# A change to a kernel

A Trainium2 kernel in raw Bass. Each change is traced through the code before it is run; then its result is given, and at the end why.

## The inputs

From the reference program:

~~~python
D_MODEL = 2048
BATCH = 1
SEQ = 512
DEPTH = 1
MIX_W = D_MODEL
ATT_W = MIX_W // 2
HEAD_DIM = 128
N_ATT_HEADS = ATT_W // HEAD_DIM
CONV_W = MIX_W // 4
CONV_TAPS = 3
POOL_W = MIX_W - ATT_W - CONV_W
POOL_WINDOWS = (2, 4, 8, 16)
POOL_GROUP = POOL_W // len(POOL_WINDOWS)
Q_BLOCK = 128
LN_EPS = 1e-5
DEEPNORM_ALPHA = (2 * DEPTH) ** 0.25
DEEPNORM_BETA = (8 * DEPTH) ** -0.25
IN_WIDTHS = (ATT_W, ATT_W, ATT_W, ATT_W, N_ATT_HEADS,
             CONV_W, CONV_W, CONV_W, CONV_W, POOL_W, POOL_W)
IN_W = sum(IN_WIDTHS)
IN_SPLITS = tuple(sum(IN_WIDTHS[:i + 1]) for i in range(len(IN_WIDTHS) - 1))
CHUNK = 64
D_MIX = D_MODEL
ATTN_WIDTH = D_MIX // 2
SSD_WIDTH = D_MIX - ATTN_WIDTH
ATTN_HEAD_DIM = 128
ATTN_Q_HEADS = ATTN_WIDTH // ATTN_HEAD_DIM
ATTN_KV_HEADS = 2
ROPE_THETA = 500000.0
ROPE_PARTIAL_DIV = 4
IDX_HEADS = 16
IDX_HEAD_DIM = 64
IDX_TOPK_MAX = 256
SSD_HEAD_DIM = 64
SSD_HEADS = SSD_WIDTH // SSD_HEAD_DIM
SSD_GROUPS = 4
SSD_STATE = 128
SSD_CONV = 4
def setup_inputs(seed=0):
    out = dict(first_inputs(seed))
    for name, value in second_inputs(seed + 1).items():
        if name != "x":
            out[name + "_2"] = value
    return out
def setup_inputs(seed=0):
    import zlib
    import numpy as np
    out = dict(_drawn_inputs(seed))
    spreads = {}
    factors = {'pool_scale': 4.027, 'conv_b_2': 8.0, 'd_skip_2': 2.692, 'ln_b_2': 5.569}
    for name, (base, spread) in spreads.items():
        noise = np.random.default_rng([zlib.crc32(name.encode()), seed]).standard_normal(out[name].shape)
        drawn = base * np.exp(spread * noise) if base else spread * noise
        out[name] = __import__('jax').numpy.asarray(drawn.astype(out[name].dtype))
    for name, factor in factors.items():
        out[name] = (out[name] * factor).astype(out[name].dtype)
    return out
~~~

## The kernel

This version passes the check below. Parts that the changes do not touch are left out, as marked.

~~~python
from contextlib import ExitStack, contextmanager
import concourse.bass as bass
from concourse import mybir
import numpy as np
P = 128
S = 512
D = 2048
QB = S // P
KT = D // P
UNIT = 1024
UK = UNIT // P
HEADS = 8
SSD_HEADS = 16
GROUPS = 4
# ... lines 15 to 19 left out
BIG = 1e30
# ... lines 21 to 28 left out
T_IDX = T_SSD + 6 * GROUPS
# ... lines 30 to 39 left out
PC = {}
# ... lines 41 to 45 left out
class Steps:
    def __init__(self, eng, sem):
        self.eng, self.sem, self.n, self.off = eng, sem, 0, 0
    def __call__(self, ins):
        ins.then_inc(self.sem, 1)
# ... lines 51 to 61 left out
def at(i, n=1):
    return bass.ds(i, n)
def tile_at(first, n, i=0, per=0):
    return (first + n) // 2 + i * (per // 2), (first + n) % 2
BACK_ORDER = [list(range(12)) + [15, 14, 13, 12], list(range(8, 16)) + list(range(8))]
def block_kernel(nc, x_t, x_rows, w_fg, stream, params, pool_w, ln1, ln2, rope_idx, rope_qk, out):
    fp32, fp32r = mybir.dt.float32, mybir.dt.float32r
# ... lines 69 to 74 stand in the diff
        def sem(name):
            return ctx.enter_context(nc.semaphore(name))
        planes_hi = sb("planes_hi", [P, KT, S], fp32r)
# ... lines 78 to 82 left out
        kT = sb("kT", [P, 2, S])
        vN = sb("vN", [P, 2, QB, P])
        qT = sb("qT", [P, S])
        vT = sb("vT", [P, S])
        gT = sb("gT", [P, S])
        gate = sb("gate", [P, S])
        tmp = sb("tmp", [P, S])
        padded = sb("padded", [P, 16 + S])
        bias = sb("bias", [P, QB, S])
        probs = sb("probs", [P, QB, S])
        probsT = sb("probsT", [P, QB, S])
        wide = sb("wide", [P, D])
        rope_q = sb("rope_q", [P, 2, S])
        ident = sb("ident", [P, P])
        upper = sb("upper", [P, P])
        last_row = sb("last_row", [P, P])
        ones = sb("ones", [P, P])
        par = sb("par", [P, NPAR])
        cumT = sb("cumT", [SSD_HEADS, S])
        cumN = sb("cumN", [P, QB, 16])
# ... lines 103 to 114 left out
        ea = sb("ea", [SSD_HEADS, 1])
        sqrt_table = sb("sqrt_table", [P, 1])
        causal = rope_q[:, 1, :]
        cum_row = rope_q[0:SSD_HEADS, 0, :]
        poolw = probsT[:, 0, :].rearrange("p (g d) -> p g d", g=4)
        gamma = probsT[:, :, :].rearrange("p a b -> p (a b)")
        beta = wide[:, :]
        gamma1 = [kT[:, 0, :], kT[:, 1, :], rope_q[:, 0, :], rope_q[:, 1, :]]
        beta1 = [vN[:, 0, :, :].rearrange("p j n -> p (j n)"), vN[:, 1, :, :].rearrange("p j n -> p (j n)"), qT, vT]
        xdt = wide[:, 0:1024].rearrange("p (c f) -> p c f", c=QB)
        states = wide[:, 1024:2048].rearrange("p (c f) -> p c f", c=QB)
        resid = [bias, probs]
        fg_raw = vN[:, 0, 0, :].rearrange("p (k c) -> p k c", k=KT)
# ... lines 128 to 130 left out
        def row(r):
            return feats[:, 4 * r:4 * r + 4, :].rearrange("p a b -> p (a b)")
        def half_row(r, i):
            return row(r)[:, HALF * i:HALF * i + HALF]
        rope_i = feats[:, 6:8, :]
# ... lines 136 to 143 stand in the diff
        banks = [ctx.enter_context(nc.psum_tensor(f"bank{i}", [P, S], fp32)) for i in range(8)]
        ACC, B, O, M = banks[0:2], banks[2:6], banks[6], banks[7]
        SETS = [B, [ACC[1], ACC[0], O, M]]
        BACK_SETS = [SETS, SETS[::-1]]
        TURNED = [B, B, [O, M, B[0], B[1]], [B[2], B[3], O, M]]
        SCORES = [[B[1], B[2], B[3]], [B[0], O, M]]
        raw_loaded = [sem(f"raw_loaded{s}") for s in range(4)]
        hi_ready, lo_ready, unit_used = sem("hi_ready"), sem("lo_ready"), sem("unit_used")
        acc_taken = sem("acc_taken")
# ... lines 153 to 156 left out
        rope_i_loaded, rope_q_loaded = sem("rope_i_loaded"), sem("rope_q_loaded")
        consts, waits_passed = sem("consts"), sem("waits_passed")
        plane_hi, planes_ready = sem("plane_hi"), sem("planes_ready")
        act_steps, dve_steps, pool_steps = sem("act_steps"), sem("dve_steps"), sem("pool_steps")
# ... lines 161 to 171 left out
        var_ready, root_ready, rstd_ready = sem("var_ready"), sem("root_ready"), sem("rstd_ready")
        rows_scaled, rows_normed = sem("rows_scaled"), sem("rows_normed")
        rest_normed, rows_summed = sem("rest_normed"), sem("rows_summed")
# ... lines 175 to 180 stand in the diff
        relu_done = sem("relu_done")
        keys_found, keys_taken = sem("keys_found"), sem("keys_taken")
# ... lines 183 to 189 stand in the diff
            def load(m, s):
                sp.dma_start(raw[:, s, :], stream[at(4 * m + s - 2), :, :].rearrange("u p n -> p (u n)"))\
                    .then_inc(raw_loaded[s], 16)
# ... lines 193 to 215 left out
        def _(pool):
            step = Steps(pool, pool_steps)
            def select(ap, op, fill, base, pattern, mult):
                step(nc.gpsimd.affine_select(out=ap, in_=ap, compare_op=op, fill=fill, base=base,
                                             pattern=pattern, channel_multiplier=mult))
            nc.gpsimd.memset(w_hi[:, 0:2, :].bitcast(fp32), 0.0).then_inc(fg_zeroed, 1)
            step(nc.gpsimd.memset(ident[:, :], 0.0))
# ... lines 223 to 230 stand in the diff
            nc.gpsimd.memset(ones[:, :], 1.0).then_inc(consts, 1)
            def low_part(m, s):
# ... lines 233 to 248 left out
        def _(pe):
            def mm(o, a, b, start=True, stop=True):
                return nc.tensor.matmul(o, a, b, start=start, stop=stop)
            def turn(o, a):
                k = a.shape[0]
                return nc.tensor.transpose(o, a, ident[0:k, 0:k])
            def project_first():
                pe.wait_ge(first_ready, 2)
                for e in range(KT):
# ... lines 258 to 262 left out
                    mm(M[:, :], fg_w[:, e, :], planes_hi[:, e, :], e == 0, False)
                    fg_last = mm(M[:, :], fg_w[:, e, :], planes_lo[:, e, :], False, e == KT - 1)
                    if k == UK - 1:
                        fg_last.then_inc(unit_used, 1)
                    mm(ACC[1][:, :], hi, planes_hi[:, e, :], e == 0, False)
                    mm(ACC[1][:, :], hi, planes_lo[:, e, :], False, False)
                    last = mm(ACC[1][:, :], lo, planes_hi[:, e, :], False, e == KT - 1)
                last.then_inc(unit_used, 2)
            def project(tile, acc_before, planes_cut=None, between=None):
# ... lines 272 to 274 left out
                for u in range(2):
                    s = 2 * p + u
                    pe.wait_ge(lo_ready, 4 * m + s - 3)
                    for k in range(UK):
# ... lines 279 to 282 left out
                        mm(ACC[p][:, :], hi, planes_hi[:, e, :], e == 0, False)
                        mm(ACC[p][:, :], hi, planes_lo[:, e, :], False, False)
                        last = mm(ACC[p][:, :], lo, planes_hi[:, e, :], False, e == KT - 1)
# ... lines 286 to 288 left out
            def project_half(tile, half, acc_before=None):
# ... lines 290 to 292 left out
                tokens = slice(256 * half, 256 * half + 256)
                for u in range(2):
# ... lines 295 to 297 left out
                    for k in range(UK):
# ... lines 299 to 302 left out
                        mm(ACC[p][:, tokens], hi, planes_hi[:, e, tokens], e == 0, False)
                        mm(ACC[p][:, tokens], hi, planes_lo[:, e, tokens], False, False)
                        last = mm(ACC[p][:, tokens], lo, planes_hi[:, e, tokens], False, e == KT - 1)
                    if half == 1:
                        last.then_inc(unit_used, 1)
            def head_scores(g):
                for i in range(QB):
                    n = P * (i + 1)
                    mm(B[i][:, 0:n], qT[:, P * i:n], kT[:, g, 0:n]).then_inc(scores_done, 1)
# ... lines 312 to 326 left out
            def turn_and_spread(h):
# ... lines 328 to 332 left out
                mm(O[:, :], ones[0:HEADS, :], cum_row[0:HEADS, :]).then_inc(cum_spread, 1)
# ... lines 334 to 371 left out
            def pool_window(g):
                pe.wait_ge(pool_in, 4 - g)
                mm(O[:, :], poolw[:, g, :], tmp[:, :]).then_inc(pool_done, 1)
# ... lines 375 to 379 left out
            def back_products(blk, db, n, s, k, r):
                e, rows, o = BACK_ORDER[blk][n], slice(P * r, P * r + P), BACK_SETS[blk][db % 2][r][:, :]
                hi, lo = w_hi[:, s, S * k:S * k + S], w_lo[:, s, S * k:S * k + S]
                mm(o, planes_hi[:, e, rows], hi, n == 0, False)
                mm(o, planes_hi[:, e, rows], lo, False, False)
                return mm(o, planes_lo[:, e, rows], hi, False, n == KT - 1)
# ... lines 386 to 441 left out
            turn_rows(3)
            project_half(tile_at(T_MISC, 0), 1)
            project_half(tile_at(T_SSD, 0), 1)
            def prepare():
                pe.wait_ge(prep_turn, 5)
                srcs = [cumT[:, :]] + [probs[0:SSD_HEADS, k, :] for k in range(4)]
                for k, src in enumerate(srcs):
                    for i in range(QB):
                        c = 64 * k + 16 * i
                        last = turn(M[:, c:c + 16], src[:, P * i:P * i + P])
                last.then_inc(prep_turned, 1)
            def spread_decay():
                pe.wait_ge(prep_ready, 1)
                mm(O[:, 0:64], last_row[:, :], ecumN[:, :, :].rearrange("p c h -> p (c h)")).then_inc(decay_spread, 1)
            def idx_scores(t):
                pe.wait_ge(idx_roped, t + 1)
                for i in range(1, QB):
                    n = P * (i + 1)
                    if t:
                        pe.wait_ge(relu_done, 6 * (t - 1) + 2 * i)
# ... lines 462 to 468 stand in the diff
            def ssd_turn(g):
                xbc = XBC[g % 2]
                pe.wait_ge(silu_done, 6 * g + 4)
                for c in range(QB):
                    chunk = slice(P * c, P * c + P)
                    last = mm(B[0][:, chunk], xbc[:, 0, chunk], xbc[:, 1, chunk])
# ... lines 475 to 481 stand in the diff
                    last.then_inc(ssd_mm, 1)
            def ssd_states(g):
                pe.wait_ge(ssd_vec, VEC_STEPS * g + 3)
                for c in range(QB - 1):
# ... lines 486 to 498 stand in the diff
                    if c:
# ... lines 500 to 508 stand in the diff
                    ssd_tile(6 * it)
                if g >= 1:
                    ssd_squares(g - 1)
                if g >= 0:
                    ssd_turn(g)
                ssd_tile(6 * it + 1)
                if g < 0:
# ... lines 516 to 535 stand in the diff
                    ssd_head(g, 3)
            project(tile_at(T_IDX, 6), T_IDX + 6 - SK - 1)
            ssd_squares(GROUPS - 1)
# ... lines 539 to 547 left out
            turn_v(O, feats[:, 2, :])
            turn_v(M, feats[:, 3, :])
# ... lines 550 to 567 left out
            project_back(1, T_BACK2, {1: lambda: head_turn(a), 3: lambda: head_pv(a, 1, B[0])}, {})
        @block.scalar
        def _(act):
            step = Steps(act, act_steps)
            def signal(ins, s, value):
                ins.then_inc(s, 1)
                act.wait_ge(s, value)
            def round_first(u, value):
                act.wait_ge(raw_loaded[2 + u], 16)
                signal(nc.scalar.activation(w_hi[:, 2 + u, :], raw[:, 2 + u, :], ACT.Copy), first_hi, value)
# ... lines 578 to 586 left out
            def take(tile, dst, count):
                m, p = tile
                act.wait_ge(unit_used, 4 * m + 2 * p + 2)
                signal(nc.scalar.activation(dst, ACC[p][:, :], ACT.Copy), acc_taken, count)
            def exp_gate(count):
                signal(nc.scalar.activation(gate[:, :], gT[:, :], ACT.Exp, scale=-1.0), gate_exp, count)
            def head_exps(a):
                for i in range(QB):
                    n = P * (i + 1)
                    act.wait_ge(logits_ready, 4 * a + i + 1)
                    signal(nc.scalar.activation(probs[:, i, 0:n], probs[:, i, 0:n], ACT.Exp, bias=nmax[:, i:i + 1],
                                                scale=-1.0, accum_out=rowsum[:, i:i + 1]),
                           probs_ready, 4 * a + i + 1)
            def cut_hi(k, value):
                signal(nc.scalar.activation(planes_hi[:, k, :], feats[:, k, :], ACT.Copy), plane_hi, value)
# ... lines 602 to 618 left out
            signal(nc.scalar.activation(xs, M[0:HEADS, :], ACT.Identity,
                                        bias=par[0:HEADS, PC["b_f"]:PC["b_f"] + 1]), acc_taken, 1)
# ... lines 621 to 668 left out
            def back_and_norm(blk, first, rows_in, after_cut):
# ... lines 670 to 687 left out
                if blk:
                    for db in range(4):
                        cols = slice(S * db, S * db + S)
                        act.dma_start(gamma1[db][:, :], ln1[0:1, cols].to_broadcast([P, S])).then_inc(ln1_loaded[db], 16)
                        act.dma_start(beta1[db][:, :], ln1[1:2, cols].to_broadcast([P, S])).then_inc(ln1_loaded[db], 16)
                    act.dma_start(gamma, ln2[0:1, :].to_broadcast([P, D])).then_inc(ln_loaded, 16)
                    act.dma_start(beta, ln2[1:2, :].to_broadcast([P, D])).then_inc(ln_loaded, 16)
# ... lines 695 to 701 left out
                step(nc.scalar.activation(sqrt_table[:, :], ones[:, 0:1], ACT.Sqrt))
                def root(r):
                    n = 4 * blk + r + 1
                    act.wait_ge(var_ready, n)
                    signal(nc.scalar.activation(rstd[:, r, 0:1], mv[:, r, 1:2], ACT.Sqrt, bias=EPS), root_ready, n)
                def scale_rows(r, part):
                    n = 4 * blk + r + 1
                    act.wait_ge(rstd_ready, n)
                    signal(nc.scalar.activation(part, part, ACT.Identity, bias=rstd[:, r, 1:2], scale=rstd[:, r, 0:1]),
                           rows_scaled, n)
                def store_rows(r):
                    for i, ready, value in ((1, rest_normed, 2 * r + 1), (0, rows_normed, r + 1),
                                            (2, rest_normed, 2 * r + 2)):
                        act.wait_ge(ready, value)
                        act.dma_start(out[P * r:P * r + P, NORM_CUTS[r][i]:NORM_CUTS[r][i + 1]], norm_part(r, i))\
                            .then_inc(rows_stored, 16)
                def cut_turned(r):
                    for b in range(4):
                        n, bank = 4 * r + b + 1, TURNED[r][b]
                        if b < 2:
                            act.wait_ge(rows_turned, n)
                            for k in range(4):
                                cols, e = bank[:, P * k:P * k + P], 4 * b + k
                                ins = nc.scalar.activation(cols, cols, ACT.Identity,
                                                           bias=par[:, PC["ln1_b"] + e:PC["ln1_b"] + e + 1],
                                                           scale=par[:, PC["ln1_g"] + e:PC["ln1_g"] + e + 1])
                            signal(ins, act_scaled, 2 * r + b + 1)
# ... lines 729 to 733 left out
                def store_z(r):
                    act.wait_ge(rest_scaled, r + 1)
                    act.dma_start(h_rows[P * r:P * r + P, :], row(r)).then_inc(rows_stored, 16)
# ... lines 737 to 758 left out
                            store_rows(r - 1)
                    store_rows(QB - 1)
# ... lines 761 to 767 stand in the diff
            act.wait_ge(prep_turn, 1)
            step(nc.scalar.activation(ea[:, :], par[0:SSD_HEADS, PC["a_log"]:PC["a_log"] + 1], ACT.Exp))
            step(nc.scalar.activation(R[1], R[1], ACT.Exp))
            signal(nc.scalar.activation(R[1], R[1], ACT.Ln, bias=1.0), prep_turn, 2)
# ... lines 772 to 781 stand in the diff
                    if k == 0:
                        act.wait_ge(feat_done, 16 + 2 * (it - 1))
# ... lines 784 to 791 left out
                else:
                    if it >= 2:
                        act.wait_ge(feat_done, 16 + 2 * (it - 1))
                    src = Z[it % 2][k - 4]
                    if it == 1:
                        act.wait_ge(rows_stored, STORED[0])
                    take(t, src, T_SSD - SK + n + 1)
                if n:
# ... lines 800 to 812 stand in the diff
                for i in range(1, QB):
                    for half in range(2):
# ... lines 815 to 821 left out
            for it in range(GROUPS + 1):
                for k in range(6):
# ... lines 824 to 826 left out
                        act.dma_start(rope_i, rope_idx).then_inc(rope_i_loaded, 16)
                    if it and 1 <= k <= 4:
# ... lines 829 to 834 stand in the diff
            t = tile_at(T_IDX, 7)
            turn_round(t)
# ... lines 837 to 839 left out
            for k, dst in enumerate((kT[:, 0, :], kT[:, 1, :], feats[:, 2, :], feats[:, 3, :])):
                t = tile_at(T_KV, k)
                turn_round(t)
                take(t, dst, T_KV - SK + k + 1)
# ... lines 844 to 846 left out
            take(t, tmp[:, :], T_HEAD2 - SK + 1)
            for g, src in ((0, O), (1, M)):
                act.wait_ge(v_turned, HEADS + 1 + g)
                signal(nc.scalar.activation(vN[:, g, :, :].rearrange("p j n -> p (j n)"), src[:, :], ACT.Copy),
# ... lines 851 to 853 left out
            take(t, gT[:, :], T_HEAD2 - SK + 2)
            exp_gate(17)
            with step.loop(1, HEADS, 0) as h:
# ... lines 857 to 860 left out
                take(t, tmp[:, :], T_HEAD2 - SK + 2 * h + 1)
                t = tile_at(T_HEAD2, 1, h, 2)
                turn_round(t)
                act.wait_ge(feat_done, 16 + 2 * GROUPS + h)
                take(t, gT[:, :], T_HEAD2 - SK + 2 * h + 2)
# ... lines 866 to 868 left out
        def _(dve):
            V = nc.vector
            step = Steps(dve, dve_steps)
            def signal(ins, s, value):
                ins.then_inc(s, 1)
                dve.wait_ge(s, value)
            def stt(o, a, scalar, b, op0, op1):
                return V.scalar_tensor_tensor(out=o, in0=a, scalar=scalar, in1=b, op0=op0, op1=op1)
            def waited():
                dve.sem_inc(waits_passed, 1)
            def col(name, i=0):
                return par[:, at(PC[name] + i)]
            def sigmoid(g):
                step(V.tensor_scalar(g, g, 1.0, None, ADD))
                step(V.reciprocal(g, g))
            def cut_lo(k, value):
                dve.wait_ge(plane_hi, value)
                signal(V.tensor_sub(planes_lo[:, k, :], feats[:, k, :], planes_hi[:, k, :].bitcast(fp32)),
                       planes_ready, value)
# ... lines 888 to 890 left out
            def pick_cum_row(a):
                signal(V.tensor_scalar(cum_row[0:HEADS, :], cumT[0:HEADS, :], ident[0:HEADS, at(a)], None, MULT),
                       cum_row_ready, a + 1)
            def logit_bias(a):
                dve.wait_ge(cum_spread, a + 1)
                for i in range(QB):
                    n = P * (i + 1)
                    step(stt(bias[:, i, 0:n], O[:, 0:n], cumN[:, i, at(a)], causal[:, S - n:S], SUB, ADD))
            def head_softmax(a):
                for i in range(QB):
                    n = P * (i + 1)
                    dve.wait_ge(scores_done, 4 * a + i + 1)
                    step(stt(probs[:, i, 0:n], B[i][:, 0:n], -SCALE, bias[:, i, 0:n], MULT, ADD))
                    signal(V.tensor_reduce(nmax[:, i:i + 1], probs[:, i, 0:n], AX, MIN), logits_ready, 4 * a + i + 1)
            def head_gate(count):
                dve.wait_ge(gate_exp, count)
                sigmoid(gate[:, :])
                step(V.tensor_mul(gate[:, :], gate[:, :], gT[:, :]))
# ... lines 909 to 915 left out
            def head_take_turned(a):
                dve.wait_ge(probs_turned, a + 1)
                for j in range(QB):
                    ins = V.tensor_copy(probsT[:, j, P * j:S], B[j][:, P * j:S])
# ... lines 920 to 930 left out
            def first_low(u, value):
                dve.wait_ge(first_hi, value)
# ... lines 933 to 993 left out
            for n, g in enumerate((3, 2, 1, 0)):
# ... lines 995 to 1000 left out
                for lev in range(g + 1):
                    dst = bufs[lev % 2]
# ... lines 1003 to 1014 left out
            def back_and_norm(blk, first):
# ... lines 1016 to 1025 left out
                def norm_rows(r):
# ... lines 1027 to 1029 left out
                    for i in (1, 2):
                        part = norm_part(r, i)
                        signal(stt(part, part, rstd[:, r, 0:1], beta[:, NORM_CUTS[r][i]:NORM_CUTS[r][i + 1]], MULT, ADD),
# ... lines 1033 to 1040 left out
                def scale_rest(r):
                    part = half_row(r, 1)
                    signal(V.tensor_scalar(part, part, rstd[:, r, 0:1], rstd[:, r, 1:2], MULT, ADD), rest_scaled, r + 1)
                def scale_turned(r):
                    for b in (2, 3):
                        dve.wait_ge(rows_turned, 4 * r + b + 1)
                        for k in range(4):
                            cols, e = TURNED[r][b][:, P * k:P * k + P], 4 * b + k
                            ins = V.tensor_scalar(cols, cols, col("ln1_g", e), col("ln1_b", e), MULT, ADD)
                        signal(ins, bank_scaled, 2 * r + b - 1)
# ... lines 1051 to 1058 left out
                def finish_resid(db):
                    dve.wait_ge(resid_loaded[db % 2], 16 * (2 * blk + db // 2 + 1))
                    if blk:
                        x = resid[db % 2][:, :, :]
                        dve.wait_ge(ln1_loaded[db], 32)
                        step(V.tensor_mul(x, x, gamma1[db][:, :].unsqueeze(1).to_broadcast([P, QB, S])))
                        step(V.tensor_add(x, x, beta1[db][:, :].unsqueeze(1).to_broadcast([P, QB, S])))
# ... lines 1066 to 1100 left out
            def rope(dst, src, lanes, table, mask, ins_signal, value, scratch):
# ... lines 1102 to 1104 left out
                step(V.tensor_mul(dst[0:lanes, :], src[0:lanes, :], table[0:lanes, 0, :]))
                ins = V.tensor_add(dst[0:lanes, :], dst[0:lanes, :], scratch[0:lanes, :])
                if ins_signal is None:
                    step(ins)
                else:
                    signal(ins, ins_signal, value)
            swap8 = [i + 8 if i < 8 else i - 8 if i < 16 else i for i in range(32)]
            swap16 = [(i + 16) % 32 for i in range(32)]
            R = [probs[0:SSD_HEADS, k, :] for k in range(4)]
            dve.wait_ge(acc_taken, T_MISC - SK + 1)
            step(V.tensor_copy(R[0], gT[64:80, :]))
            step(V.tensor_scalar(R[0], R[0], par[0:SSD_HEADS, PC["dt_bias"]:PC["dt_bias"] + 1], None, ADD))
            signal(stt(R[1], R[0], -1.0, R[0], MULT, MIN), prep_turn, 1)
            step(V.tensor_copy(R[3], gT[96:112, :]))
            step(V.tensor_scalar(R[3], R[3], W_IDX_SCALE, None, MULT))
            step(V.tensor_copy(k_idx[0:64, :], gT[0:64, :]))
            step(V.memset(R[2], 1.0))
            dve.wait_ge(prep_turn, 2)
            step(stt(R[0], R[0], 0.0, R[1], MAX, ADD))
            step(V.tensor_scalar(R[1], R[0], ea[:, 0:1], -1.0, MULT, MULT))
            for c in range(QB):
                chunk = slice(P * c, P * c + P)
                step(V.tensor_tensor_scan(cumT[:, chunk], R[2][:, chunk], R[1][:, chunk], 0.0, MULT, ADD))
            for c in range(QB):
                chunk, end = slice(P * c, P * c + P), P * c + P - 1
                ins = V.tensor_scalar(R[1][:, chunk], cumT[:, chunk], -1.0, cumT[:, end:end + 1], MULT, ADD)
                if c < QB - 1:
                    step(ins)
                else:
                    signal(ins, prep_turn, 3)
            dve.wait_ge(prep_turn, 4)
            signal(V.tensor_mul(R[1], R[1], R[0]), prep_turn, 5)
            dve.wait_ge(prep_turned, 1)
            for k, dst in enumerate((cumN, dtN, wN, ecumN, widxN)):
                ins = V.tensor_copy(dst[:, :, :], M[:, 64 * k:64 * k + 64].rearrange("p (c h) -> p c h", c=QB))
                if k < 4:
                    step(ins)
                else:
                    signal(ins, prep_ready, 1)
            def take_decay():
                dve.wait_ge(decay_spread, 1)
                step(V.tensor_copy(chunk_decay[:, :, :], O[:, 0:64].rearrange("p (c h) -> p c h", c=QB)))
            def silu_tile(n):
                it, k = divmod(n, 6)
                dve.wait_ge(acc_taken, T_SSD - SK + n + 1)
                if it == GROUPS:
                    rope(QI[k], QI[k], P, rope_i, swap8, idx_roped, k + 1, padded[:, 16:16 + S])
                    return
                if k < 4:
                    dst = XBC[it % 2][:, k, :]
                    ch = 4 * it + k
                    step(V.tensor_scalar(dst, padded[:, 16:16 + S], col("conv_w2", 4 * ch + 3), col("conv_b2", ch), MULT, ADD))
                    for c in (2, 1, 0):
                        ins = stt(dst, padded[:, 13 + c:13 + c + S], col("conv_w2", 4 * ch + c), dst, MULT, ADD)
                        if c:
                            step(ins)
                        else:
                            signal(ins, conv_done, 4 * it + k + 1)
                else:
                    dst = Z[it % 2][k - 4]
                dve.wait_ge(silu_exp, n + 1)
                sigmoid(gate[:, :])
                signal(V.tensor_mul(dst, dst, gate[:, :]), silu_done, n + 1)
            def ssd_rows(g):
                mm0, vv0 = MM_STEPS * g, VEC_STEPS * g
                dve.wait_ge(ssd_mm, mm0 + 2)
                signal(V.tensor_copy(vT[:, :], B[3][:, :]), ssd_vec, vv0 + 1)
                for t, src in ((0, O), (1, M)):
                    dve.wait_ge(ssd_mm, mm0 + 3 + t)
                    for col_of, dst in ((dtN, xdt), (wN, states)):
                        for h in range(2):
                            d = dst[:, :, P * t + 64 * h:P * t + 64 * h + 64]
                            x = src[:, :].rearrange("p (c f) -> p c f", c=QB)[:, :, 64 * h:64 * h + 64]
                            ins = V.tensor_mul(d, x, col_of[:, :, at(4 * g + 2 * t + h)].to_broadcast([P, QB, 64]))
                            if col_of is wN and h:
# ... lines 1180 to 1199 stand in the diff
                dve.wait_ge(ssd_mm, MM_STEPS * g + 5)
                step(V.tensor_copy(states[:, 1, :], B[3][:, 0:256]))
                for c in (1, 2):
                    new, old = states[:, c + 1, :], states[:, c, :]
                    dec = chunk_decay[:, c, at(4 * g, 4)].unsqueeze(2).to_broadcast([P, 4, 64])
                    step(V.tensor_mul(new.rearrange("p (h f) -> p h f", h=4), old.rearrange("p (h f) -> p h f", h=4), dec))
                    ins = V.tensor_add(new, new, (B[3][:, 256:512] if c == 1 else O[:, 0:256]))
# ... lines 1207 to 1226 stand in the diff
            for it in range(GROUPS + 1):
                g = it - 1
                if it >= 2:
                    ssd_gated(it - 2)
                if it >= 1:
                    silu_tile(6 * it - 1)
                if it >= 2:
# ... lines 1234 to 1254 stand in the diff
                    step(V.tensor_copy(k_idx[64:128, :], k_idx[0:64, :]))
                silu_tile(6 * it + 2)
# ... lines 1257 to 1272 stand in the diff
            ssd_normed(GROUPS - 1)
            def sum_scores(t):
                for i in range(1, QB):
                    for half in range(2):
# ... lines 1277 to 1280 left out
                        if t == 0 and half == 0:
                            ins = V.tensor_scalar(bias[:, i, 0:w], relu, wi, None, MULT)
                        else:
                            ins = stt(bias[:, i, 0:w], relu, wi, bias[:, i, 0:w], MULT, ADD)
                        signal(ins, idx_summed, n)
# ... lines 1286 to 1292 left out
            for i in range(1, QB):
                step(V.memset(bias[0:64, i, P * i + 64:P * i + P], INADMISSIBLE))
            for r in range(TOPK // 8):
                for i in range(1, QB):
# ... lines 1297 to 1299 left out
                    V.max(top8[:, i, :], bias[:, i, 0:n]).then_inc(keys_found, 1)
                for i in range(1, QB):
                    n = P * (i + 1)
                    dve.wait_ge(keys_found, 3 * r + i)
                    V.match_replace(bias[:, i, 0:n], top8[:, i, :], bias[:, i, 0:n], TAKEN).then_inc(keys_taken, 1)
            dve.wait_ge(keys_taken, 3 * (TOPK // 8))
            for i in range(1, QB):
                n = P * (i + 1)
                step(V.tensor_scalar(bias[:, i, 0:n], bias[:, i, 0:n], TAKEN, BIG, ALU.not_equal, MULT))
            step(V.memset(bias[:, 0, 0:P], 0.0))
            step(V.memset(bias[0:64, 0, 64:P], BIG))
            dve.wait_ge(rope_q_loaded, 16)
            dve.wait_ge(acc_taken, T_KV - SK + 2)
            rope(kT[:, 0, :], kT[:, 0, :], P, rope_q, swap16, None, 0, padded[:, 16:16 + S])
            rope(kT[:, 1, :], kT[:, 1, :], P, rope_q, swap16, k_roped, 1, padded[:, 16:16 + S])
            def rope_head(h):
                dve.wait_ge(acc_taken, T_HEAD2 - SK + 2 * h + 1)
                rope(qT, tmp, P, rope_q, swap16, q_roped, h + 1, padded[:, 16:16 + S])
# ... lines 1318 to 1336 left out
            head_finish(a, HEADS - 1, 32, B[0])
            cut_back(1, 9, KT)
            back_and_norm(1, T_BACK2)
def rope_table(rows, cols):
    rot = cols // 4
# ... lines 1342 to 1346 left out
    table = np.zeros((rows, cols, 2, S), f32)
# ... lines 1348 to 1423 left out
~~~

## The check

Each version is built for the chip and then run in the instruction-level simulator with its race detector on. The run must end, and the outputs must be finite and agree with the reference within bounds. A version can fail by a data race, a semaphore race, a deadlock, NaN or inf, wrong values, a read of memory that it has not written, or a refusal by the build. The simulator fills memory that was never written with NaN and refuses most reads of bytes that still belong to an earlier tile. The race detector takes semaphore waits and drains, with what follows from them, as order. Queue order serves between TensorE's matmuls and transposes, except in the row-tile case below; on another engine it does not order a compute instruction's write after an earlier compute instruction's read, whatever the distance. It also counts as data races, when nothing orders them, two engines on one PSUM bank and 32-partition quadrant, reads included; two matmuls from different row tiles of one tiling mode into one bank and quadrant; and two Pool instructions in which different Q7 cores both read or both write the same 16 partitions, the cores being counted from each operand's start partition. A wait on an engine's compute instruction covers its earlier compute instructions. Most reads of SBUF or PSUM bytes last written under another tensor's name are refused, padding included.

## Change 1, to the kernel above

~~~diff
--- before.py
+++ after.py
@@ -69,6 +69,7 @@
     ACT, ALU, AX = mybir.ActivationFunctionType, mybir.AluOpType, mybir.AxisListType.X
     MULT, ADD, SUB, MIN, MAX = ALU.mult, ALU.add, ALU.subtract, ALU.min, ALU.max
     h_rows = nc.dram_tensor("h_rows", [S, D], fp32, kind="Internal").ap()
+    decay_dram = nc.dram_tensor("decay_dram", [2 * SSD_HEADS, S], fp32, kind="Internal").ap()
     with ExitStack() as ctx:
         def sb(name, shape, dt=fp32):
             return ctx.enter_context(nc.sbuf_tensor(name, shape, dt))
@@ -136,8 +137,9 @@
         k_idx = vN[:, 1, :, :].rearrange("p j n -> p (j n)")
         XBC = [probs, feats]
         Z = [[probsT[:, 0, :], probsT[:, 1, :]], [feats[:, 4, :], feats[:, 5, :]]]
-        LB = [tmp[:, :], probsT[:, 2, :]]
-        EB = [probsT[:, 3, :], qT[:, :]]
+        LB = [rope_q[:, 0, :], rope_q[:, 1, :], vN[:, 0, :, :].rearrange("p j n -> p (j n)"), probsT[:, 2, :]]
+        EB = [probsT[:, 3, :], qT[:, :], kT[:, 0, :], kT[:, 1, :]]
+        SQ = [tmp[:, :], probsT[:, 2, :]]
         QI = [probs[:, 0, :], probs[:, 1, :], probs[:, 2, :], probs[:, 3, :], probsT[:, 0, :], probsT[:, 1, :],
               feats[:, 0, :], feats[:, 1, :]]
         RELU = [[tmp, qT, vT], [gT, probsT[:, 2, :], probsT[:, 3, :]]]
@@ -175,6 +177,7 @@
         rows_turned, rows_stored = sem("rows_turned"), sem("rows_stored")
         rest_scaled, act_scaled, bank_scaled = sem("rest_scaled"), sem("act_scaled"), sem("bank_scaled")
         ln1_loaded = [sem(f"ln1_loaded{db}") for db in range(4)]
+        decay_kept, decay_loaded = sem("decay_kept"), [sem(f"decay_loaded{r}") for r in range(4)]
         prep_turn, prep_turned = sem("prep_turn"), sem("prep_turned")
         prep_ready, decay_spread = sem("prep_ready"), sem("decay_spread")
         idx_roped, idx_scored, idx_summed = sem("idx_roped"), sem("idx_scored"), sem("idx_summed")
@@ -183,7 +186,7 @@
         k_roped, q_roped = sem("k_roped"), sem("q_roped")
         conv_done, silu_exp, silu_done = sem("conv_done"), sem("silu_exp"), sem("silu_done")
         ssd_mm, ssd_vec, ssd_exp = sem("ssd_mm"), sem("ssd_vec"), sem("ssd_exp")
-        MM_STEPS, VEC_STEPS, EXP_STEPS = 14, 17, 10
+        MM_STEPS, VEC_STEPS, EXP_STEPS = 10, 13, 6
         block = ctx.enter_context(nc.Block())
         @block.sync
         def _(sp):
@@ -223,8 +226,8 @@
             select(ident[:, :], ALU.not_equal, 1.0, 0, [[-1, P]], 1)
             step(nc.gpsimd.memset(causal, 0.0))
             select(causal[:, S - P:S], ALU.is_ge, BIG, 0, [[-1, P]], 1)
-            step(nc.gpsimd.memset(upper[:, :], 0.0))
-            select(upper[:, :], ALU.is_ge, -BIG, 0, [[1, P]], -1)
+            step(nc.gpsimd.memset(upper[:, :], 1.0))
+            select(upper[:, :], ALU.is_ge, 0.0, 0, [[1, P]], -1)
             step(nc.gpsimd.memset(last_row[:, :], 0.0))
             select(last_row[:, :], ALU.not_equal, 1.0, -(P - 1), [[0, P]], 1)
             step(nc.gpsimd.memset(padded[:, 0:16], 0.0))
@@ -462,7 +465,7 @@
                     for half in range(2):
                         lanes = slice(64 * half, 64 * half + 64)
                         if t == 0 and SCORES[half][i - 1] is M:
-                            pe.wait_ge(ssd_exp, EXP_STEPS * (GROUPS - 1) + 9)
+                            pe.wait_ge(ssd_exp, EXP_STEPS * (GROUPS - 1) + 5)
                         mm(SCORES[half][i - 1][:, 0:n], QI[t][lanes, P * i:n], k_idx[lanes, 0:n]).then_inc(idx_scored, 1)
             def ssd_tile(n):
                 project(tile_at(T_SSD, n), T_SSD + n - SK - 1)
@@ -475,7 +478,7 @@
                 last.then_inc(ssd_mm, 1)
                 for src, dst in ((0, B[3]), (2, O), (3, M)):
                     if src == 3 and g:
-                        pe.wait_ge(ssd_exp, EXP_STEPS * (g - 1) + 9)
+                        pe.wait_ge(ssd_exp, EXP_STEPS * (g - 1) + 5)
                     for c in range(QB):
                         chunk = slice(P * c, P * c + P)
                         last = turn(dst[:, chunk], xbc[:, src, chunk])
@@ -486,13 +489,10 @@
                     dst = (B[3] if c < 2 else O)[:, 256 * (c % 2):256 * (c % 2) + 256]
                     last = mm(dst, vT[:, P * c:P * c + P], states[:, c, :])
                 last.then_inc(ssd_mm, 1)
-            def ssd_spread(g, r):
-                pe.wait_ge(ssd_vec, VEC_STEPS * g + (4, 6, 10, 13)[r])
-                mm([M, O][r % 2][:, :], ones[0:SSD_HEADS, :], gT[0:SSD_HEADS, :]).then_inc(ssd_mm, 1)
             def ssd_head(g, r):
-                pe.wait_ge(ssd_vec, VEC_STEPS * g + (10, 13, 15, 16)[r])
+                pe.wait_ge(ssd_vec, VEC_STEPS * g + (7, 9, 11, 12)[r])
                 lanes = slice(64 * (r % 2), 64 * (r % 2) + 64)
-                dst, L, E = B[1 + r // 2], LB[r % 2], EB[r % 2]
+                dst, L, E = B[1 + r // 2], LB[r], EB[r]
                 for c in range(QB):
                     chunk = slice(P * c, P * c + P)
                     last = mm(dst[lanes, chunk], xdt[:, c, 64 * r:64 * r + 64], L[:, chunk], True, c == 0)
@@ -500,9 +500,9 @@
                         last = mm(dst[lanes, chunk], states[:, c, 64 * r:64 * r + 64], E[:, chunk], False, True)
                 last.then_inc(ssd_mm, 1)
             def ssd_squares(g):
-                pe.wait_ge(ssd_vec, VEC_STEPS * g + 17)
-                mm(M[:, :], ones[:, :], LB[0], True, False)
-                mm(M[:, :], ones[:, :], LB[1], False, True).then_inc(ssd_mm, 1)
+                pe.wait_ge(ssd_vec, VEC_STEPS * g + 13)
+                mm(M[:, :], ones[:, :], SQ[0], True, False)
+                mm(M[:, :], ones[:, :], SQ[1], False, True).then_inc(ssd_mm, 1)
             for it in range(GROUPS + 1):
                 g = it - 1
                 if it:
@@ -516,20 +516,15 @@
                     prepare()
                 else:
                     ssd_states(g)
-                    ssd_spread(g, 0)
                 ssd_tile(6 * it + 2)
                 if g < 0:
                     spread_decay()
-                else:
-                    ssd_spread(g, 1)
                 ssd_tile(6 * it + 3)
                 if g >= 0:
                     ssd_head(g, 0)
-                    ssd_spread(g, 2)
                 ssd_tile(6 * it + 4)
                 if g >= 0:
                     ssd_head(g, 1)
-                    ssd_spread(g, 3)
                 ssd_tile(6 * it + 5)
                 if g >= 0:
                     ssd_head(g, 2)
@@ -761,7 +756,6 @@
             back_and_norm(0, T_BACK1, x_rows, {1: lambda: turn_round(tile_at(T_POOL, 7))})
             SK = BACK_TILES
             act.wait_ge(planes_ready, 48)
-            act.dma_start(rope_q[:, :, :], rope_qk).then_inc(rope_q_loaded, 16)
             turn_round(tile_at(T_MISC, 0))
             take(tile_at(T_MISC, 0), gT[:, :], T_MISC - SK + 1)
             R = [probs[0:SSD_HEADS, k, :] for k in range(4)]
@@ -772,10 +766,24 @@
             act.wait_ge(prep_turn, 3)
             step(nc.scalar.activation(R[1], R[1], ACT.Exp))
             signal(nc.scalar.activation(R[2], cumT[:, :], ACT.Exp), prep_turn, 4)
+            act.dma_start(decay_dram[0:SSD_HEADS, :], cumT[:, :]).then_inc(decay_kept, 16)
+            act.dma_start(decay_dram[SSD_HEADS:2 * SSD_HEADS, :], R[2]).then_inc(decay_kept, 16)
+            def load_decay(g, r, of, dst):
+                row = SSD_HEADS * of + 4 * g + r
+                act.dma_start(dst, decay_dram[row:row + 1, :].to_broadcast([P, S])).then_inc(decay_loaded[r], 16)
             def ssd_tile(it, k):
                 n = 6 * it + k
                 t = tile_at(T_SSD, n)
                 turn_round(t)
+                if it and k == 0:
+                    if it == 1:
+                        act.wait_ge(decay_kept, 32)
+                    for r in range(4):
+                        if r < 3:
+                            load_decay(it - 1, r, 0, LB[r])
+                        load_decay(it - 1, r, 1, EB[r])
+                if it and k == 1:
+                    load_decay(it - 1, 3, 0, LB[3])
                 if k == 0 and it >= 2:
                     ssd_root(it - 2)
                 if it == GROUPS:
@@ -800,13 +808,11 @@
                     act.wait_ge(silu_done, n)
                 signal(nc.scalar.activation(gate[:, :], src, ACT.Exp, scale=-1.0), silu_exp, n + 1)
             def ssd_exps(g, r):
-                act.wait_ge(ssd_vec, VEC_STEPS * g + (7, 9, 12, 14)[r])
-                n = EXP_STEPS * g + 2 * r + 1
-                signal(nc.scalar.activation(LB[r % 2], LB[r % 2], ACT.Exp), ssd_exp, n)
-                signal(nc.scalar.activation(EB[r % 2], [M, O][r % 2][:, :], ACT.Exp), ssd_exp, n + 1)
+                act.wait_ge(ssd_vec, VEC_STEPS * g + (5, 6, 8, 10)[r])
+                signal(nc.scalar.activation(LB[r], LB[r], ACT.Exp), ssd_exp, EXP_STEPS * g + r + 1)
             def ssd_root(g):
-                act.wait_ge(ssd_mm, MM_STEPS * g + 14)
-                n = EXP_STEPS * g + 9
+                act.wait_ge(ssd_mm, MM_STEPS * g + 10)
+                n = EXP_STEPS * g + 5
                 signal(nc.scalar.activation(gT[:, :], M[:, :], ACT.Ln, bias=EPS, scale=1.0 / 256), ssd_exp, n)
                 signal(nc.scalar.activation(gT[:, :], gT[:, :], ACT.Exp, scale=-0.5), ssd_exp, n + 1)
             def relu_scores(t):
@@ -829,6 +835,7 @@
                         ssd_exps(it - 1, k - 1)
             t = tile_at(T_IDX, 6)
             turn_round(t)
+            act.dma_start(rope_q[:, :, :], rope_qk).then_inc(rope_q_loaded, 16)
             ssd_root(GROUPS - 1)
             act.wait_ge(feat_done, 16 + 2 * GROUPS)
             take(t, QI[6], T_IDX - SK + 7)
@@ -1180,20 +1187,18 @@
                                 signal(ins, ssd_vec, vv0 + 2 + t)
                             else:
                                 step(ins)
-            def pick_row(g, r, value):
-                signal(V.tensor_scalar(gT[0:SSD_HEADS, :], cumT[:, :], ident[0:SSD_HEADS, at(4 * g + r)], None, MULT),
-                       ssd_vec, VEC_STEPS * g + value)
             def segments(g, r, value):
+                dve.wait_ge(decay_loaded[r], 32 * (g + 1))
                 for c in range(QB):
-                    chunk = slice(P * c, P * c + P)
-                    ins = stt(LB[r % 2][:, chunk], [M, O][r % 2][:, chunk], cumN[:, c, at(4 * g + r)], upper[:, :], SUB, ADD)
+                    cols = LB[r][:, P * c:P * c + P]
+                    ins = V.tensor_scalar(cols, cols, cumN[:, c, at(4 * g + r)], 0.0, SUB, MIN)
                     if c < QB - 1:
                         step(ins)
                     else:
                         signal(ins, ssd_vec, VEC_STEPS * g + value)
             def operands(g, r, value):
-                dve.wait_ge(ssd_exp, EXP_STEPS * g + 2 * r + 2)
-                L, E = LB[r % 2], EB[r % 2]
+                dve.wait_ge(ssd_exp, EXP_STEPS * g + r + 1)
+                L, E = LB[r], EB[r]
                 step(V.tensor_mul(L, L, B[0][:, :]))
                 signal(V.tensor_mul(E, E, XBC[g % 2][:, 1, :]), ssd_vec, VEC_STEPS * g + value)
             def ssd_carry(g):
@@ -1207,20 +1212,20 @@
                     if c == 1:
                         step(ins)
                     else:
-                        signal(ins, ssd_vec, VEC_STEPS * g + 5)
+                        signal(ins, ssd_vec, VEC_STEPS * g + 4)
             def ssd_gated(g):
-                dve.wait_ge(ssd_mm, MM_STEPS * g + 13)
+                dve.wait_ge(ssd_mm, MM_STEPS * g + 9)
                 for t in range(2):
-                    sq, z = LB[t], Z[g % 2][t]
+                    sq, z = SQ[t], Z[g % 2][t]
                     step(stt(sq, XBC[g % 2][:, 2 + t, :], col("d_skip", 2 * g + t), B[1 + t][:, :], MULT, ADD))
                     step(V.tensor_mul(z, z, sq))
                     ins = V.tensor_mul(sq, z, z)
                     if t:
-                        signal(ins, ssd_vec, VEC_STEPS * g + 17)
+                        signal(ins, ssd_vec, VEC_STEPS * g + 13)
                     else:
                         step(ins)
             def ssd_normed(g):
-                dve.wait_ge(ssd_exp, EXP_STEPS * g + 10)
+                dve.wait_ge(ssd_exp, EXP_STEPS * g + 6)
                 for t in range(2):
                     signal(stt(feats[:, HEADS + 2 * g + t, :], Z[g % 2][t], col("norm_w", 2 * g + t), gT[:, :],
                                MULT, MULT), feat_done, 17 + 2 * g + t)
@@ -1234,21 +1239,18 @@
                     ssd_normed(it - 2)
                 if it >= 1:
                     ssd_rows(g)
-                    pick_row(g, 0, 4)
+                    scores = B[0][:, :].rearrange("p (c n) -> p c n", c=QB)
+                    step(V.tensor_mul(scores, scores, upper[:, :].unsqueeze(1).to_broadcast([P, QB, P])))
                 if it == 1:
                     dve.wait_ge(rows_stored, STORED[0])
                 silu_tile(6 * it)
                 if it >= 1:
                     ssd_carry(g)
-                    dve.wait_ge(ssd_mm, MM_STEPS * g + 6)
-                    pick_row(g, 1, 6)
-                    segments(g, 0, 7)
+                    segments(g, 0, 5)
                 silu_tile(6 * it + 1)
                 if it >= 1:
-                    dve.wait_ge(ssd_mm, MM_STEPS * g + 7)
-                    pick_row(g, 2, 8)
-                    segments(g, 1, 9)
-                    operands(g, 0, 10)
+                    segments(g, 1, 6)
+                    operands(g, 0, 7)
                 if it == 1:
                     dve.wait_ge(rope_i_loaded, 16)
                     rope(k_idx, k_idx, 64, rope_i, swap8, None, 0, bias[:, 0, :])
@@ -1257,16 +1259,13 @@
                 if it == 0:
                     take_decay()
                 if it >= 1:
-                    dve.wait_ge(ssd_mm, MM_STEPS * g + 9)
-                    pick_row(g, 3, 11)
-                    segments(g, 2, 12)
-                    operands(g, 1, 13)
+                    segments(g, 2, 8)
+                    operands(g, 1, 9)
                 silu_tile(6 * it + 3)
                 if it >= 1:
-                    dve.wait_ge(ssd_mm, MM_STEPS * g + 11)
-                    segments(g, 3, 14)
-                    operands(g, 2, 15)
-                    operands(g, 3, 16)
+                    segments(g, 3, 10)
+                    operands(g, 2, 11)
+                    operands(g, 3, 12)
                 silu_tile(6 * it + 4)
             ssd_gated(GROUPS - 1)
             silu_tile(6 * GROUPS + 5)
~~~

### Trace

1. Hunks in order.
 - `decay_dram` [32, 512] Internal DRAM is added.
 - `LB` becomes four tiles: rope_q 0, rope_q 1, vN group 0, probsT 2. `EB` becomes probsT 3, qT, kT 0, kT 1. `SQ` is tmp and probsT 2.
 - Semaphores `decay_kept` and `decay_loaded[0..3]` are added. Step counts become 10, 13, 6.
 - `upper` becomes a 1/0 mask.
 - PE: `ssd_spread` is removed; waits are renumbered.
 - Act: the `rope_qk` load moves to T_IDX 6; two stores to DRAM and broadcast loads are added; `ssd_exps` shrinks.
 - DVE: `pick_row` is removed; `segments` is SUB then MIN; the scores are masked in B[0].

2. Count of `ssd_mm` per group. `ssd_turn` gives 1 for B[0], then 3 for B[3], O, M: 4. `ssd_states` gives 5, heads 6 to 9, squares 10. That matches MM_STEPS = 10, `ssd_gated` at 9, `ssd_root` at 10. `ssd_rows` waits mm0+2, 3, 4 and `ssd_carry` waits +5, both consistent.

3. Count of `ssd_vec`. `ssd_rows` 1, 2, 3; carry 4; segments(0) 5; segments(1) 6; operands(0) 7; segments(2) 8; operands(1) 9; segments(3) 10; operands(2) 11; operands(3) 12; gated 13. PE heads wait (7, 9, 11, 12), Act exps wait (5, 6, 8, 10). `ssd_exp`: exps 1 to 4, root 5 and 6. All agree.

4. Deadlock trace. Act at k=1..4 runs `ssd_exps(g, k-1)`. Exps(0) needs vec 5, which follows `silu_tile(6it)` and carry; carry needs mm 5, emitted by PE after tile 6it+1. The old chain had the same carry dependency, with spread 0 after states. Operands(0) waits exp 1 after silu 6it+1 and segments(1). Exps(0) sits in Act's k=1 iteration, by the printed condition `if it and 1 <= k <= 4`. Whether it precedes or follows the tile, segments(0) needs only earlier silu tiles, the carry and its loads. Exps(1) at k=2 needs segments(1), issued after silu 6it+1, whose exp is from k=1. Exps(2) at k=3 needs segments(2), after silu 6it+2. Exps(3) at k=4 needs segments(3), after silu 6it+3. No cycle: each segment follows only silus of an earlier k, and the carry, loads and operands, which need nothing later.

5. `decay_loaded` counts. For r=0,1,2, at k=0 both L and E load: 32 per group. For r=3, E loads at k=0 and L at k=1: 32 per group. `segments` waits 32(g+1). Could increments of the next group meet a wait early? The next loads issue at it+1, k=0. That is safe if DVE has passed the earlier wait, which step 9 examines.

6. WAR on the buffers at group g+1. Loads at it+1, k=0 are issued after `turn_round(t)` for tile 6(it+1), whose body is left out. The previous Act action is the exp for k=5 at it, which needs `take` of tile 6it+5. PE emits `ssd_head(g, 1)` before tile 6it+5 and `ssd_head(g, 2)` after it, then `ssd_head(g, 3)` only after tile 6it+5 as well or after the next tile.
 - Are LB[2], EB[2], LB[3], EB[3] read by PE when the load overwrites them? The last visible lines are `ssd_tile(6 * it + 5)`, `ssd_head(g, 2)`, then `ssd_head(g, 3)`, then the next iteration's `ssd_tile(6 * it)`.
 - The load follows `turn_round` of tile 6(it+1). If that waits only for raw data or earlier `unit_used`, head 2 and 3 might be unfinished.

7. What does `turn_round` do? In other uses, as `turn_round(t); act.wait_ge(feat_done, ...); take(t, ...)`, it comes before `take`, and `take` itself waits `unit_used` at 4m+2p+2. So `turn_round` precedes the completion wait. From its name and `hi_ready`, it rounds the raw weights into w_hi for a later tile, reusing the slots of tile t-1 perhaps. It has to wait on `unit_used` for the slot it overwrites. With four slots (two tiles), the round made while handling tile t fills a slot pair for a tile ahead, so it waits for PE to have finished a unit of an earlier or the current tile. If it rounds tile t+1 into slots of tile t-1, it waits only on tile t-1 = 6it+5, which is before head 2. If it rounds tile t+2, it waits on tile t, after head 2 and 3. The body is left out.

8. Does any printed line order the loads otherwise? For L of r=3 the load sits at k=1, deliberately later: LB[3] is probsT 2, which is SQ[1]. SQ[1] of group g-1 is written by `ssd_gated(it-2)` and read by `ssd_squares(g-1)`. At k=0 `ssd_root(it-2)` waits `ssd_mm` at 10(it-1), the squares, after the k=0 loads; so k=1's LB[3] load is ordered after the squares' read. That closes LB[3].

9. The rest, LB[0..2] and EB[0..3], load before `ssd_root`. Readers are heads 0 to 3 on PE of group it-2. Act at k=5 of the previous iteration waits `silu_done` n at its tile, which is DVE's silu of k=4, after operands(3). So DVE's reads of L and E are done, and `decay_loaded` waits of the previous group are passed, before the k=0 loads. Only PE's heads 2 and 3 remain: LB[2], EB[2], EB[3]. They need a wait on `ssd_mm` 8, 9 or on `unit_used` of tile 6it.

10. Evidence on `turn_round`. The kernel before block-0's end says `{1: lambda: turn_round(tile_at(T_POOL, 7))}` inside `back_and_norm`, and `project` waits `lo_ready` at 4m+s-3. PE tiles lag by `acc_before`: `project(tile, T_SSD + n - SK - 1)` waits for take of tile n-2 (ACC pair). `load(m, s)` reads `stream[4m+s-2]`, raw having four slots. `round_first(u)` handles slots 2 and 3 as the first tile (p=1), so w_hi slots 2p+u belong to tile parity p. `turn_round(t)` followed by `take(t)` with the first `tile_at(T_MISC, 0)` after back: with only two slot pairs, a call named by t before `take(t)` plausibly rounds the next tile t+1 into slots of t-1, or tile t itself. If it rounded t itself, PE could not begin t before it, and the wait would be on tile t-2. Under these readings it does not cover head 2 and 3 of the tile t-1 interval.

11. A different cover: PE's tile 6(it+1) follows heads 2 and 3, and the heads are about 8 small fp32 matmul groups. Act at the load has taken tile 6it+5, passed silu_done of 6it+4, and executed the exp at k=5. DVE's `ssd_gated` waits mm 9, but it precedes `silu_tile(6it-1)` and Act's k=0 `silu_done` wait, if `n: act.wait_ge(silu_done, n)`, comes after the take, hence after the loads. Nothing printed covers it.

12. Other first writers. For it=1, `decay_kept` 32 guards DRAM reads; the stores follow `signal(..., prep_turn, 4)` on cumT and R[2]. R[2] is probs 2, which is XBC[0] tile 2, rewritten by silu at n=2 of it=0 with conv. The store's read of probs[0:16, 2] must finish before that DVE write, but `decay_kept` is waited only at it=1.

13. Test this: DVE writes `XBC[0][:, 2, :]` in `silu_tile(2)`, the `tensor_scalar` into `dst`. Its waits are `acc_taken` for tile 2 and prior steps. Act issued the DMA of R[2] before take of tile 2, but issue is not completion; by the Trainium skill's page "DMA: Bandwidth & Descriptors" only the completion semaphore shows that the transfer is done. Act waits `decay_kept` first at `it == 1`, k = 0. XBC[0] = probs is used when it % 2 == 0, so it=0 writes probs 2. The DVE chain (prep_turn 5, acc_taken, dve steps) never includes `decay_kept`. So the DMA read of R[2] and DVE's write of probs 2 are unordered on every schedule. cumT is not rewritten.

14. Values: min(cum_t - cum_s, 0), then exp, times masked scores, matches the old exp of the masked difference. `upper` with `[[1, P]]`, -1 keeps 1 where free index ≥ partition. The scores' in-place PSUM multiply has one PSUM input and waits mm 4 through `ssd_rows`. Values look right.

15. Weighing: the R[2] store has no completion wait before probs 2 is rewritten by `silu_tile(2)`, and the printed waits leave it open. The group-to-group reload against heads 2 and 3 is a possible second race. Both point to a race detected by the detector rather than wrong values. The forecast is a data race, first on probs rows 0 to 15 of plane 2.

Verdict before the run: it fails with a data race (chance of passing: 12 in 100).

### Result

The version failed with a data race.

~~~text
RaceCondition: Single-core race (core 0)
WRITE(probs) without proper synchronization with prior op READ(probs) that updates decay_kept to 32, but this WRITE only waited on decay_kept >= 0. The prior op is SDMA packets on HWDGE queue of Activation (qActDynamicHW) engines 0,1,2,3,4,5,6,7,8,9,10,11,12,13,14,15 (#11 on engine 0).
Prior Instruction I-8343 : ACT DMACopy out=[dt.float32@decay_dram_set+8192:[[512, 16], [1, 512]]] in=[dt.float32@probs_set+1024:[[2048, 16], [1, 512]]] queue=qActDynamicHW mode=Copy oob_is_err=True cce_op=AluOpType.bypass single_packet=False ant_dge_precooked=True  update:S[decay_kept]+=16
Current Instruction I-10310 : DVE TensorScalarPtr wait:S[acc_taken]>=61 out=[dt.float32@probs_set+1024:[[2048, 128], [1, 512]]] in=[dt.float32@padded_set+16:[[528, 128], [1, 512]], dt.float32@par_set+28:[[163, 128], [1, 1]], dt.float32@par_set+83:[[163, 128], [1, 1]]] op0=AluOpType.mult reverse0=False op1=AluOpType.add reverse1=False apply_transpose=False is_tensor_scalar_addr=False is_scalar_tensor_tensor=False is_tensor_tensor_scan=False negate_second_output=False  update:S[dve_steps]++1
~~~

## Trying a fix

Step 13 found it: I-8343 is the store of `R[2]`, and I-10310 is the first write of `silu_tile(2)`, which waited on `decay_kept` >= 0. That write needs 32. Step 9's reload is the same slip if `turn_round` does not wait for tile `6 * it`; `ssd_mm` at the older group's 9 would then order it.

~~~diff
--- before.py
+++ after.py
@@ -779,4 +779,6 @@
                     if it == 1:
                         act.wait_ge(decay_kept, 32)
+                    else:
+                        act.wait_ge(ssd_mm, MM_STEPS * (it - 2) + 9)
                     for r in range(4):
                         if r < 3:
@@ -1161,4 +1163,6 @@
                     dst = XBC[it % 2][:, k, :]
                     ch = 4 * it + k
+                    if n == 2:
+                        dve.wait_ge(decay_kept, 32)
                     step(V.tensor_scalar(dst, padded[:, 16:16 + S], col("conv_w2", 4 * ch + 3), col("conv_b2", ch), MULT, ADD))
                     for c in (2, 1, 0):
~~~

Both stores must land before plane 2 of `probs` is rewritten, and they depend on nothing later. The added `ssd_mm` wait orders the reloads after heads 2 and 3; those heads precede tile `6 * it` on PE and need only earlier vector steps, so no cycle arises. The remaining risk is a hidden race on the newly borrowed `vN`, `kT` or `rope_q`, whose other users are partly left out. Chance of passing: 77 in 100.

The patched version passed the check.

The run confirms that the DVE wait cures the reported race; it was not run on a chip. The Act wait was not tested alone. "Step 9's reload is the same slip" rests on a guess at the left-out body of `turn_round`, so that wait may be more than is needed. The store of `cumT` does not read plane 2 of `probs`; the write has to wait for both stores only because they share `decay_kept`. An Act wait on `decay_kept` before `take` of tile 2 would also do.

## Why change 1 failed

The rule comes from the Trainium skill's page "DMA: Bandwidth & Descriptors": only the full completion increment shows that a DMA is done. Before the change no DMA read `R[2]`; PE's transposes did, and DVE waited for them through `prep_turned`.

On a chip the order is equally missing, but the takes of three projected tiles separate the accesses, so actual corruption is unclear (not run).

The trace in hindsight. The forecast was right. Steps 12 and 13 decided it, and they hold.

The recount agrees: `ssd_mm` 1 + 3 + 1 + 4 + 1 = 10, `ssd_vec` ends at 13, `ssd_exp` is 4 + 2 = 6, and each `decay_loaded[r]` gets 32 per group.

Steps 7 and 10 guess at the left-out body of `turn_round`, and the second fault of steps 6 to 11 (reload of `LB[2]`, `EB[2]`, `EB[3]` against heads 2 and 3) rests on it. The patched version adds a wait there, so its pass does not show whether that fault existed. The order may lie in the left-out lines already.

To carry over. When a change adds a DMA that stores a scratch tile, find the next writer of those bytes under every alias and trace that engine's waits back to the DMA's completion semaphore, not to its issue.
